# A change to a kernel

A Trainium2 kernel in raw Bass. Each change is traced through the code before it is run; then its result is given, and at the end why.

## The inputs

From the reference program:

~~~python
D_MODEL = 2048
BATCH = 1
SEQ = 256
DEPTH = 2
HEAD_DIM = 128
N_HEADS = D_MODEL // HEAD_DIM
D_MIX = N_HEADS * HEAD_DIM
FOX_HEADS = N_HEADS // 2
NSA_HEADS = N_HEADS - FOX_HEADS
NSA_KV_HEADS = 2
NSA_GROUP = NSA_HEADS // NSA_KV_HEADS
CMP_BLOCK = 32
CMP_STRIDE = 16
SEL_BLOCK = 64
SEL_TOPK = 16
WINDOW = 512
Q_BLOCK = 128
SEL_Q_CHUNK = 16
D_FF = 5632
CONV_WIDTH = 3
ROPE_THETA = 10000.0
FORGET_BIAS_INIT = 3.0
FORCE_BONUS = 1000.0
NEG_INF = -1e30
TINY = 1e-30
EPS = 1e-6
D_IN = 3 * FOX_HEADS * HEAD_DIM + FOX_HEADS + NSA_HEADS * HEAD_DIM + 6 * NSA_KV_HEADS * HEAD_DIM + 3 * NSA_HEADS
kernel_name = "hymba_fox_nsa_convffn_adaln"
_drawn_inputs = setup_inputs
def setup_inputs(seed: int = 0) -> dict:
    key = jax.random.key(seed)
    ks = jax.random.split(key, 20)
    f32 = jnp.float32
    nrm = lambda k, shape, sc: jax.random.normal(k, shape, f32) * sc
    L, D, HD = DEPTH, D_MODEL, HEAD_DIM
    return {
        "x": nrm(ks[0], (BATCH, SEQ, D), 1.0),
        "c": nrm(ks[1], (BATCH, D), 1.0),
        "attn_norm_g": 1.0 + nrm(ks[2], (L, D), 0.01),
        "ffn_norm_g": 1.0 + nrm(ks[3], (L, D), 0.01),
        "w_ada": nrm(ks[4], (L, D, 6 * D), 0.5 * D ** -0.5),
        "b_ada": nrm(ks[5], (L, 6 * D), 0.01),
        "w_in": nrm(ks[6], (L, D, D_IN), D ** -0.5),
        "b_fgate": FORGET_BIAS_INIT + nrm(ks[7], (L, FOX_HEADS), 0.5),
        "cmp_pos_k": nrm(ks[8], (L, CMP_BLOCK, HD), 0.02),
        "cmp_pos_v": nrm(ks[9], (L, CMP_BLOCK, HD), 0.02),
        "w_cmp1_k": nrm(ks[10], (L, CMP_BLOCK * HD, HD), (CMP_BLOCK * HD) ** -0.5),
        "w_cmp2_k": nrm(ks[11], (L, HD, HD), HD ** -0.5),
        "w_cmp1_v": nrm(ks[12], (L, CMP_BLOCK * HD, HD), (CMP_BLOCK * HD) ** -0.5),
        "w_cmp2_v": nrm(ks[13], (L, HD, HD), HD ** -0.5),
        "w_out": nrm(ks[14], (L, D_MIX, D), D_MIX ** -0.5),
        "w_up": nrm(ks[15], (L, D, 2 * D_FF), D ** -0.5),
        "conv_w": nrm(ks[16], (L, CONV_WIDTH, 2 * D_FF), CONV_WIDTH ** -0.5),
        "conv_b": nrm(ks[17], (L, 2 * D_FF), 0.01),
        "w_down": nrm(ks[18], (L, D_FF, D), D_FF ** -0.5),
        "final_norm_g": 1.0 + nrm(ks[19], (D,), 0.01),
    }
def setup_inputs(seed=0):
    import zlib
    import numpy as np
    out = dict(_drawn_inputs(seed))
    spreads = {}
    factors = {'attn_norm_g': 8.0,
     'ffn_norm_g': 8.0,
     'b_ada': 3.967,
     'cmp_pos_k': 8.0,
     'cmp_pos_v': 30.48,
     'conv_b': 8.0,
     'final_norm_g': 34.213}
    for name, (base, spread) in spreads.items():
        noise = np.random.default_rng([zlib.crc32(name.encode()), seed]).standard_normal(out[name].shape)
        drawn = base * np.exp(spread * noise) if base else spread * noise
        out[name] = __import__('jax').numpy.asarray(drawn.astype(out[name].dtype))
    for name, factor in factors.items():
        out[name] = (out[name] * factor).astype(out[name].dtype)
    return out
~~~

## The kernel

This version passes the check below. Parts that the changes do not touch are left out, as marked.

~~~python
from contextlib import ExitStack
import numpy as np
import concourse.bass as bass
from concourse import mybir
ALU = mybir.AluOpType
ACT = mybir.ActivationFunctionType
AX = mybir.AxisListType
F32 = mybir.dt.float32
F32R = mybir.dt.float32r
P = 128
D = 2048
T = 256
TB = T // P
KT = D // P
DEPTH = 2
HD = 128
FOX = 8
NSA = 8
KV = 2
GROUP = NSA // KV
# ... lines 21 to 24 left out
FF0 = 3 * FOX * HD
CB, CS = 32, 16
NC = (T - CB) // CS + 1
# ... lines 28 to 32 left out
ZQ, ZK, ZV = 0, FOX, 2 * FOX
ZNQ = 3 * FOX
ZKC, ZVC, ZKS, ZVS, ZKW, ZVW = (ZNQ + NSA + KV * n for n in range(6))
ZT = ZNQ + NSA + 6 * KV
SLOTS = 4
ASLOTS = 4
# ... lines 39 to 44 stand in the diff
V_BF = V_CB + 2 * FT
V_L = V_BF + FOX
# ... lines 47 to 52 left out
C_NEG = C_ID + P
C_TRI = C_NEG + P
# ... lines 55 to 59 left out
C_N = C_SEL + FOX
def constants():
# ... lines 62 to 71 left out
    half = HD // 2
# ... lines 73 to 77 left out
    for h in range(FOX):
        c[h, C_SEL + h] = 1.0
# ... lines 80 to 86 stand in the diff
        self.groups, self.ktiles, self.first_group = groups, ktiles, first_group
        self.first_chunk = first_chunk
        self.after, self.hands_on = after, False
        if after:
            after.hands_on = True
        self.m_per = sum(x[0] == "M" for x in items)
# ... lines 93 to 111 stand in the diff
        x = Phase(name, layer, iters, items, first_chunk=chunk, **k)
        chunk += x.chunks * iters
        ph.append(x)
        return x
# ... lines 116 to 134 stand in the diff
    for x in ph:
# ... lines 136 to 158 left out
        at = self.base + self.k if self.i is None else self.i * self.per + (self.base + self.k)
# ... lines 160 to 171 left out
def trunk(nc, xT, par, pos, consts, w_ada, w_in, w_cmp1_k, w_cmp1_v, w_cmp2_k, w_cmp2_v,
          w_out, w_up, w_down, out):
    phases, kinds = plan()
    nm = [0]
# ... lines 176 to 182 stand in the diff
        return next(x for x in phases if x.name == name and x.layer == l)
    with ExitStack() as ctx:
        at = [(nc.sbuf_base + 31) // 32 * 32]
        def place(name, shape, dt=F32, offset=None):
            size = int(np.prod(shape[1:])) * 4
            if offset is None:
                offset = at[0]
                at[0] += (size + 31) // 32 * 32
            return nc.alloc_sbuf_tensor_at(name, shape, dt, offset=offset)
# ... lines 192 to 197 left out
        raw = place("raw", [P, SLOTS, 4, 512])
        wlo = place("wlo", [P, SLOTS, 4, 512], F32R, offset=ring)
# ... lines 200 to 205 stand in the diff
        ada_raw = place("ada_raw", [P, ASLOTS, 512])
# ... lines 207 to 225 left out
        c_sb = inside("c_sb", [P, C_N])
# ... lines 227 to 233 left out
        w2 = inside("w2", [P, 2, P])
# ... lines 235 to 242 left out
        lf = inside("lf", [P, TB, FOX])
        ln1 = inside("ln1", [P, TB, FOX])
        gel = inside("gel", [P, KV * NC])
        kcT = inside("kcT", [P, KV * NC])
        vc = inside("vc", [P, KV, P])
# ... lines 248 to 255 left out
        xb = place("xb", [P, 2, CB, KV * NC], offset=arena + ZK * T * 4)
# ... lines 257 to 264 left out
        ps = ctx.enter_context(nc.psum_tensor("ps", [P, 8, 512], F32))
        sem = {}
        def S(name):
            if name not in sem:
                sem[name] = ctx.enter_context(nc.semaphore(name))
            return sem[name]
        full = [S(f"slot_full{n}") for n in range(SLOTS)]
        ada_full = [S(f"ada_full{n}") for n in range(ASLOTS)]
# ... lines 273 to 279 stand in the diff
        conv_y, conv_done, silu_done, prod_done, acthi, act_ready = (
# ... lines 281 to 285 left out
        x_done, cact_ready, ones_ready = S("x_done"), S("cact_ready"), S("ones_ready")
        dve_own, act_own, pool_own = S("dve_own"), S("act_own"), S("pool_own")
        xsq_ready, xhi_ready, xlo_ready, ext_sum, lg_ready, eg_ready, lf_ready, cum_ready, bias_ready = (
            S(n) for n in ("xsq_ready", "xhi_ready", "xlo_ready", "ext_sum", "lg_ready", "eg_ready", "lf_ready",
                           "cum_ready", "bias_ready"))
        xb_ready, gel_ready, cmp_ready, cmpc_ready, vsw_t, vsw_ready = (
            S(n) for n in ("xb_ready", "gel_ready", "cmp_ready", "cmpc_ready",
                           "vsw_t", "vsw_ready"))
# ... lines 294 to 296 left out
        pt_ready, ptc_ready, pv_ready, ohi_ready, o_done = (
            S(n) for n in ("pt_ready", "ptc_ready", "pv_ready", "ohi_ready", "o_done"))
# ... lines 299 to 302 left out
        def rows(w, k0, kn):
            return w[k0 * P:(k0 + kn) * P, :].rearrange("(k p) n -> p k n", p=P)
        def tiles_out(x, i=None):
            n = x.iters if i is None else i
            return n * (4 * x.groups) + (BANKS + 4 * x.g0)
        def n_of(l, n):
            return (NSA + FOX) * l + n
        block = ctx.enter_context(nc.Block())
        @block.sync
        def _(sp):
# ... lines 313 to 326 stand in the diff
                l = x.layer
# ... lines 328 to 330 left out
                if kind == "P":
                    return rows(w_ada, 4 * q, 4)[:, :, bass.ds(i * 512, 512)]
# ... lines 333 to 340 stand in the diff
                if x.name == "down":
                    return rows(w_down[l], k0, kn)[:, :, bass.ds(i * 512, 512)]
                return [rows(w_up[l], k0, kn)[:, :, bass.ds(i * 512 + (g * 256 + v * FF), 256)] for v in range(2)]
            def stream(x, i):
                for posn, item in enumerate(y for y in x.items if y[0] != "A"):
# ... lines 346 to 356 left out
                    for d_, s_ in parts:
                        sp.dma_start(d_, s_).then_inc(full[slot], 16)
            sp.dma_start(par_sb[:], par).then_inc(par_loaded, 16)
            sp.dma_start(x_sb[:], xT).then_inc(x_loaded, 16)
            for x in phases:
# ... lines 362 to 368 stand in the diff
                    sp.dma_start(c_sb[:], consts).then_inc(ext_loaded, 16)
                    sp.dma_start(w2[:, 0, :], w_cmp2_k[l]).then_inc(ext_loaded, 16)
                    sp.dma_start(w2[:, 1, :], w_cmp2_v[l]).then_inc(ext_loaded, 16)
                    sp.dma_start(pos_sb[:], pos[l]).then_inc(ext_loaded, 16)
                    sp.dma_start(wx[:, :, 0:FOX], rows(w_in[l], 0, KT)[:, :, FF0:FF0 + FOX]).then_inc(ext_loaded, 16)
                    sp.dma_start(wx[:, :, FOX:32], rows(w_in[l], 0, KT)[:, :, NG0:D_IN]).then_inc(ext_loaded, 16)
# ... lines 375 to 380 left out
        def ring_pos(x, posn):
            return sum(y[0] != "A" for y in x.items[:posn])
        def arrived(eng, x, i, posn):
            per, n = x.r_per // SLOTS, ring_pos(x, posn)
            eng.wait_ge(full[n % SLOTS], i * (32 * per) + 32 * (x.s0 // SLOTS + n // SLOTS + 1))
# ... lines 386 to 392 stand in the diff
            return sum(y[0] == "M" for y in x.items[:posn])
        def m_index(x, i, posn):
            return i * x.m_per + (x.m0 + sum(y[0] == "M" for y in x.items[:posn]))
        def a_index(x, i, posn):
            return i * x.a_per + (x.a0 + tiles_of_ada(x.items[:posn]))
# ... lines 398 to 403 stand in the diff
                slot, high = ring_pos(x, posn) % SLOTS, m_pos(x, posn) % HSLOTS
                pe.wait_ge(lo_ready, m + 1)
                if x.name == "outn":
# ... lines 407 to 413 stand in the diff
                first, last = q == 0, q == len(x.ktiles) - 1
                k0, kn = sum(x.ktiles[:q]), x.ktiles[q]
                rhs = {"down": actb, "outn": ob}.get(x.name, hb)
                for b in range(BANKS):
                    if first:
                        pe.wait_ge(bank_free, i * (4 * x.groups) + (4 * (x.g0 + g) + b + 1))
                    for k in range(kn):
# ... lines 421 to 423 left out
                        mm = pe.matmul(ps[:, b, T:2 * T], wlo[:, slot, k, w], rhs[:, k0 + k, 0:T],
                                       start=False, stop=last and k == kn - 1)
# ... lines 426 to 450 stand in the diff
                    repeat(pe, 0, x.iters, body)
            def norm(n):
                if n:
                    pe.wait_ge(sq_added, BANKS + KT * n)
# ... lines 455 to 459 left out
            def prelude(l, step):
                if step == 0:
                    pe.wait_ge(xlo_ready, l + 1)
                    for tb in range(TB):
                        for k in range(KT):
# ... lines 465 to 467 left out
                            pe.matmul(dst, hi, wxhi[:, k, :], start=k == 0, stop=False)
# ... lines 469 to 513 stand in the diff
                    diag = tb == kb
                    mm = pe.matmul(dst, q[:, tb * P:(tb + 1) * P], keys[:, kb * P:(kb + 1) * P],
                                   start=True, stop=not (left is not None or diag))
                    if left is not None:
                        mm = pe.matmul(dst, left[0:40, tb * P:(tb + 1) * P], right[0:40, kb * P:(kb + 1) * P],
# ... lines 519 to 522 left out
            def nsa_scores(l, i, j):
                n = i * 2 + j
                if j == 0 and isinstance(i, int):
                    pe.wait_ge(cmpc_ready, 2 * l + 2)
                    pe.wait_ge(vsw_ready, l + 1)
                    pe.wait_ge(bias_ready, l + 1)
                else:
                    pe.wait_ge(p_ready, n + n_of(l, 0))
                pe.wait_ge(stage_ready, n + (NSA * l + 1))
                for tb in range(TB):
                    pe.matmul(ps[:, 5, T + P + tb * 16:T + P + tb * 16 + NC], qn[:, j, tb * P:(tb + 1) * P],
                              kcT[:, j * NC:(j + 1) * NC], start=True, stop=True)
                scores(5, qn[:, j], z[:, ZKS + j, :], n)
                scores(6, qn[:, j], z[:, ZKW + j, :], n).then_inc(s_ready, 1)
            def turn_cs(l, i, j):
                n = i * 2 + j
                pe.wait_ge(pn_ready, n + n_of(l, 1))
                if l or not (isinstance(n, int) and n == 0):
                    pe.wait_ge(ptc_ready, n * 2 + 24 * l)
                for tb in range(TB):
                    pe.transpose(ps[:, 4, tb * P:(tb + 1) * P], prc[:, tb, :], ident)
                for m in range(2):
                    mm = pe.transpose(ps[:, 4, (m + 2) * P:(m + 3) * P], pr[:, j, 0, m * P:(m + 1) * P], ident)
                mm.then_inc(pt_ready, 1)
            def turn_sw(l, i, j):
                pe.wait_ge(ptc_ready, (i * 2 + j) * 2 + (24 * l + 1))
                pe.transpose(ps[:, 4, 0:P], pr[:, j, 0, 2 * P:3 * P], ident)
                for m in range(3):
                    mm = pe.transpose(ps[:, 4, (m + 1) * P:(m + 2) * P], pr[:, j, 1, m * P:(m + 1) * P], ident)
                mm.then_inc(pt_ready, 1)
            def nsa_values(l, i, j):
                n = i * 2 + j
                pe.wait_ge(ptc_ready, n * 2 + (24 * l + 2))
# ... lines 556 to 563 stand in the diff
                    pe.matmul(ps[:, 7, P:T], v[:, 1, :], t[:, T:3 * P], start=False, stop=False)
                    mm = pe.matmul(ps[:, 7, 0:T], v[:, 0, :], t[:, 0:T], start=False, stop=u == 1)
                mm.then_inc(pv_ready, 1)
            def nsa_heads(l, i, step):
                later = not (isinstance(i, int) and i == 0)
                if step == 0:
# ... lines 570 to 572 left out
                    nsa_scores(l, i, 0)
# ... lines 574 to 583 stand in the diff
                pe.wait_ge(r_ready, FOX * l + h + 1)
                pe.wait_ge(p_ready, n_of(l, NSA + max(h - 1, 0)))
                pe.transpose(ps[:, 5 + h % 2, 3 * P:4 * P], z[:, ZV + h, 0:P], ident)
                scores(5 + h % 2, z[:, ZQ + h, :], z[:, ZK + h, :], h, Lb, Rb[:, h % 2, :]).then_inc(s_ready, 1)
            def fox_turn(l, h):
                pe.wait_ge(pn_ready, n_of(l, NSA + h + 1))
# ... lines 590 to 605 left out
            for l in range(DEPTH):
# ... lines 607 to 614 stand in the diff
                turn_cs(l, last, 1)
# ... lines 616 to 626 left out
        def _(act):
# ... lines 628 to 638 left out
            def early(x):
                for posn in early_steps(x):
                    split_hi(x, 0, posn)
# ... lines 642 to 689 left out
            def run(x, beside=None):
                def body(i, first):
                    for posn, item in enumerate(x.items):
                        if item[0] == "M":
                            if not (first and posn in early_steps(x)):
                                split_hi(x, i, posn)
                            _, g, q = item
                            if q < 4 and g:
                                evac(x, i, g - 1, q)
                            elif q < 4 and not first:
                                evac(x, i - 1, x.groups - 1, q)
                            elif q < 4 and x.after:
                                evac(x.after, x.after.iters - 1, x.after.groups - 1, q)
                            if beside:
                                beside(i, m_pos(x, posn))
                if x.m_per:
                    body(0, True)
                    repeat(act, 1, x.iters, lambda i: body(i, False))
                    if not x.hands_on:
                        for stage in range(4):
                            evac(x, x.iters - 1, x.groups - 1, stage)
            def norm(n):
# ... lines 712 to 721 left out
                for q in range(4):
# ... lines 723 to 730 left out
                    if not final:
                        act.wait_ge(hh_ready, 4 * n + q + 1)
# ... lines 733 to 739 stand in the diff
                    act.activation(wxhi[:], wx[:], ACT.Copy).then_inc(xhi_ready, 1)
                elif step == 2:
                    act.wait_ge(lg_ready, l + 1)
                    own(act.activation(ln1[:], lg[:, :, 0:FOX], ACT.Abs))
# ... lines 744 to 756 stand in the diff
                    a.then_inc(vsw_ready, 1)
# ... lines 758 to 760 left out
            def nsa_exp(l, i, j):
                act.wait_ge(nb_ready, i * 2 + n_of(l, j + 1))
# ... lines 763 to 816 left out
            def fox_high(l, h):
                act.wait_ge(pv_ready, n_of(l, NSA + h + 1))
                act.activation(hb[:, h, 0:T], ps[:, 7, 0:T], ACT.Copy).then_inc(ohi_ready, 1)
            def fox_heads(l, step):
                for lag, part in ((4, fox_copy), (2, fox_exp), (5, fox_high)):
                    if 0 <= step - lag < FOX:
# ... lines 823 to 830 stand in the diff
                    nsa_heads(l, GROUP, step)
# ... lines 832 to 837 left out
                norm(2 * l + 1)
# ... lines 839 to 845 stand in the diff
            own = Chain(dve, dve_own)
            dve.sem_inc(bank_free, BANKS)
# ... lines 848 to 853 stand in the diff
                kn = x.ktiles[x.items[posn][2]]
                slot, high = ring_pos(x, posn) % SLOTS, m_pos(x, posn) % HSLOTS
                dve.wait_ge(hi_ready, m_index(x, i, posn) + 1)
                dve.tensor_tensor(wlo[:, slot, 0:kn, :], raw[:, slot, 0:kn, :],
                                  whi[:, high, 0:kn, :].bitcast(F32), ALU.subtract).then_inc(lo_ready, 1)
            def early(x):
                for posn in early_steps(x):
                    split_lo(x, 0, posn)
            def ada_step(x, i, posn):
                kind, _, kt = x.items[posn]
                if kind == "A":
                    n = sum(y[0] == "A" for y in x.items[:posn])
                    slot, per = n % ASLOTS, x.b_per // ASLOTS
                    dve.wait_ge(ada_full[slot], i * (16 * per) + 16 * (x.b0 // ASLOTS + n // ASLOTS + 1))
# ... lines 868 to 874 stand in the diff
                        a = dve.tensor_scalar(acc[:], tile, c, None, ALU.mult)
                    else:
                        dve.wait_ge(ada_used, a_index(x, i, posn) + n)
                        a = dve.scalar_tensor_tensor(out=acc[:], in0=tile, scalar=c, in1=acc[:],
                                                     op0=ALU.mult, op1=ALU.add)
                    a.then_inc(ada_used, 1)
            def ada_out(x, i, c):
# ... lines 882 to 884 left out
                dve.tensor_tensor(mod[:, bass.ds(col, 4)], ps[:, 7, 0:4],
                                  par_sb[:, bass.ds(col + V_BA, 4)], ALU.add).then_inc(mod_ready, 1)
                dve.wait_ge(mod_ready, i * x.chunks + (first + 1))
            def out_plain(x, i, g, stage):
                l = x.layer
                if stage == 0:
                    for b in range(BANKS):
# ... lines 892 to 899 stand in the diff
                            own(dve.tensor_tensor(evb[:, b, :], ps[:, b, 0:T], evb[:, b, :], ALU.add))
                            gate_ = mod[:, bass.ds(tile + (6 * KT * l + (M_GF if x.name == "down" else M_GA)), 1)]
                            xt = flat(x_sb[:, bass.ds(tile, 1), :])
                            dve.scalar_tensor_tensor(out=xt, in0=evb[:, b, :], scalar=gate_, in1=xt,
                                                     op0=ALU.mult, op1=ALU.add).then_inc(bank_free, 1)
# ... lines 905 to 946 left out
            def run(x, beside=None, waits=0):
                def body(i, first):
                    pending = step = None
                    for posn, item in enumerate(x.items):
                        if item[0] == "M":
# ... lines 952 to 956 left out
                            _, g, q = item
# ... lines 958 to 961 left out
                            elif q < 4 and x.after:
# ... lines 963 to 973 stand in the diff
                                pending = (i, item[1])
# ... lines 975 to 992 left out
            def norm(n):
# ... lines 994 to 1008 left out
                if n == 0:
# ... lines 1010 to 1016 stand in the diff
                    low(n, 3)
# ... lines 1018 to 1031 left out
            def rope(t0, n):
                zz = z[:, t0:t0 + n, :]
                half = HD // 2
                for a, b in ((0, half), (half, 0)):
                    sin = c_sb[b:b + half, C_SIN:C_SIN + T].unsqueeze(1).broadcast_to([half, n, T])
                    last = dve.tensor_tensor(rtmp[a:a + half, 0:n, :], z[b:b + half, t0:t0 + n, :], sin, ALU.mult)
                    own(last)
                cos = c_sb[:, C_COS:C_COS + T].unsqueeze(1).broadcast_to([P, n, T])
                own(dve.tensor_tensor(zz, zz, cos, ALU.mult))
                own(dve.tensor_tensor(zz, zz, rtmp[:, 0:n, :], ALU.add))
# ... lines 1042 to 1051 left out
            def prelude(l, step, after):
                if after:
                    return
# ... lines 1055 to 1073 stand in the diff
                    own(dve.reciprocal(gate[:], gate[:]))
# ... lines 1075 to 1097 stand in the diff
                s = ps[:, 5, T + P:T + P + 32].rearrange("p (t n) -> p t n", t=TB)[:, :, 0:NC]
                own(dve.tensor_tensor(sc[:, :, 0:NC], s, cneg, ALU.add))
# ... lines 1100 to 1157 left out
            def fox_low(l, h):
                dve.wait_ge(ohi_ready, n_of(l, NSA + h + 1))
                dve.tensor_tensor(hb[:, h, T:2 * T], ps[:, 7, 0:T], hb[:, h, 0:T].bitcast(F32), ALU.subtract)\
                   .then_inc(o_done, 1)
            def fox_heads(l, step, after):
                for lag, part in ((2, fox_scale), (5, fox_low)) if after else ((0, fox_right), (2, fox_top)):
                    if 0 <= step - lag < FOX:
# ... lines 1165 to 1172 stand in the diff
                    nsa_heads(l, GROUP, step, False)
# ... lines 1174 to 1180 left out
                dve.wait_ge(bank_free, tiles_out(phase("outf", l)))
# ... lines 1182 to 1186 left out
                run(phase("down", l))
# ... lines 1188 to 1194 stand in the diff
            own = Chain(pool, pool_own)
            def load_ada(x):
                def one(i, n):
                    c = x.first_chunk + n // KT
                    if not (isinstance(i, int) and x.b0 + i * x.b_per + n < ASLOTS):
                        pool.wait_ge(ada_used, i * x.a_per + (x.a0 + n - ASLOTS + 1))
# ... lines 1201 to 1210 left out
            def loads(l, *names):
                for name in names:
                    load_ada(phase(name, l))
            for l in range(DEPTH):
                if l:
                    pool.wait_ge(x_done, 2 * l)
                own(pool.memset(Lb[:], 0.0))
# ... lines 1218 to 1224 stand in the diff
    import concourse.bacc as _bacc
# ... lines 1226 to 1254 left out
    args = [nc.dram_tensor(k, v.shape, _mybir.dt.from_np(v.dtype), kind="ExternalInput").ap()
            for k, v in arrays.items()]
    args.append(nc.dram_tensor("out_T", _OUT, _mybir.dt.float32, kind="ExternalOutput").ap())
# ... lines 1258 to 1261 left out
~~~

## The check

Each version is built for the chip and then run in the instruction-level simulator with its race detector on. The run must end, and the outputs must be finite and agree with the reference within bounds. A version can fail by a data race, a semaphore race, a deadlock, NaN or inf, wrong values, a read of memory that it has not written, or a refusal by the build. The simulator fills memory that was never written with NaN and refuses most reads of bytes that still belong to an earlier tile. The race detector takes semaphore waits and drains, with what follows from them, as order. Queue order serves between TensorE's matmuls and transposes, except in the row-tile case below; on another engine it does not order a compute instruction's write after an earlier compute instruction's read, whatever the distance. It also counts as data races, when nothing orders them, two engines on one PSUM bank and 32-partition quadrant, reads included; two matmuls from different row tiles of one tiling mode into one bank and quadrant; and two Pool instructions in which different Q7 cores both read or both write the same 16 partitions, the cores being counted from each operand's start partition. A wait on an engine's compute instruction covers its earlier compute instructions. Most reads of SBUF or PSUM bytes last written under another tensor's name are refused, padding included.

## Change 1, to the kernel above

~~~diff
--- before.py
+++ after.py
@@ -39,6 +39,7 @@
 HSLOTS = 2
 BANKS = 4
 CHUNKS = 6 * D // 512
+HIDDEN = (2, 4, 6, 7)
 V_GA, V_GF = 0, KT
 V_CW = 2 * KT
 V_CB = V_CW + 2 * FT * 3
@@ -80,7 +81,7 @@
         c[32 + h, C_SEL + h] = 1.0
     return c
 def tiles_of_ada(items):
-    return sum({"A": 1, "P": 4}.get(x[0], 0) for x in items)
+    return sum({"A": 1, "P": 2}.get(x[0], 0) for x in items)
 class Phase:
     def __init__(self, name, layer, iters, items, groups=0, ktiles=(), first_group=0, after=None, first_chunk=0):
         self.name, self.layer, self.iters, self.items = name, layer, iters, items
@@ -93,19 +94,20 @@
         self.b_per = sum(x[0] == "A" for x in items)
         self.r_per = len(items) - self.b_per
         self.a_per = tiles_of_ada(items)
-        self.chunks = self.a_per // KT
-def weave(groups, steps, adas):
+        self.chunks = self.b_per // KT + sum(x[0] == "P" for x in items) // (KT // 4)
+def weave(groups, steps, adas=()):
     out, a = [], 0
-    for g in range(groups):
-        for q in range(steps):
-            out.append(("M", g, q))
-            for _ in range(adas):
-                out.append(("A", a // KT, a % KT))
-                a += 1
+    for n in range(groups * steps):
+        out.append(("M", n // steps, n % steps))
+        for _ in range(adas[n % len(adas)] if adas else 0):
+            out.append(("A", a // KT, a % KT))
+            a += 1
     return out
 def plan():
     four = (4, 4, 4, 4)
     down = (4,) * 8 + (3,) * 4
+    one = (5, 6, 5, 0)
+    half = (2, 3, 3, 2, 2, 2, 2, 0)
     ph, chunk = [], 0
     def add(name, layer, iters, items, **k):
         nonlocal chunk
@@ -116,19 +118,20 @@
     for l in range(DEPTH):
         if l == 0:
             add("pre", l, 8, [("P", 0, r) for r in range(KT // 4)])
-        nsa = add("nsa", l, 5, weave(1, 4, 4), groups=1, ktiles=four)
-        items = weave(2, 4, 4 if l else 2)
-        for q in (3, 1):
-            at = next(n for n, y in enumerate(items) if y == ("M", 0, q + 1) or (q == 3 and y == ("M", 1, 0)))
-            items[at:at] = [("W", 0, q - 1), ("W", 0, q)]
-        foxa = add("foxa", l, 1, items, groups=2, ktiles=four, after=nsa)
-        add("foxb", l, 4, weave(1, 4, 4), groups=1, ktiles=four, first_group=2, after=foxa)
-        add("outn", l, 2, weave(2, 2, 0), groups=2, ktiles=(4, 4))
-        add("outf", l, 2, weave(2, 2, 4), groups=2, ktiles=(4, 4))
-        up = add("up", l, 11, weave(2, 4, 0 if l else 2), groups=2, ktiles=four)
-        items = [y for q in range(12)
-                 for y in [("M", 0, q)] + [("A", 0, r) for r in range(4 * q // 3, 4 * (q + 1) // 3)]]
-        add("down", l, 4, items if l == 0 else weave(1, 12, 0), groups=1, ktiles=down, after=up)
+        nsaa = add("nsaa", l, 3, weave(1, 4, one), groups=1, ktiles=four)
+        items = weave(2, 4, one)
+        for n in range(3, -1, -1):
+            s = HIDDEN[n]
+            at = items.index(("M", s // 4, s % 4)) + 1
+            items.insert(at, ("W", 0, n))
+        nsab = add("nsab", l, 1, items, groups=2, ktiles=four, first_group=3, after=nsaa)
+        foxa = add("foxa", l, 1, weave(2, 4, one if l else half), groups=2, ktiles=four, after=nsab)
+        add("foxb", l, 4, weave(1, 4, one), groups=1, ktiles=four, first_group=2, after=foxa)
+        add("outn", l, 2, weave(2, 2), groups=2, ktiles=(4, 4))
+        add("outf", l, 2, weave(2, 2, one), groups=2, ktiles=(4, 4))
+        up = add("up", l, 11, weave(2, 4, () if l else (3, 2, 2, 3, 2, 2, 2, 0)), groups=2, ktiles=four)
+        add("down", l, 4, weave(1, 12, () if l else (2, 1, 1, 2, 1, 1, 2, 1, 2, 1, 2, 0)), groups=1, ktiles=down,
+            after=up)
     assert chunk == DEPTH * CHUNKS
     s = m = a = b = g = r = 0
     kinds = []
@@ -176,7 +179,7 @@
     nw = [0]
     na = [0]
     for k in kinds:
-        na.append(na[-1] + 4 * (k == "P"))
+        na.append(na[-1] + (k == "P"))
         nm.append(nm[-1] + (k == "M"))
         nw.append(nw[-1] + (k == "W"))
     def phase(name, l):
@@ -200,6 +203,7 @@
         par_sb = place("par_sb", [P, V_N])
         mod = place("mod", [P, DEPTH * 6 * KT])
         ones = place("ones", [P, P])
+        zeros = place("zeros", [P, 4])
         acc = place("acc", [P, 512])
         cact = place("cact", [P, KT])
         acol = place("acol", [P, KT])
@@ -273,7 +277,7 @@
         acol_ready, sq_added = S("acol_ready"), S("sq_added")
         x_loaded, par_loaded, ext_loaded = S("x_loaded"), S("par_loaded"), S("ext_loaded")
         stored = S("stored")
-        w_used, w1_used, ada_used = S("w_used"), S("w1_used"), S("ada_used")
+        w_used, w1_used, ada_used, pre_used = S("w_used"), S("w1_used"), S("ada_used"), S("pre_used")
         hi_ready, lo_ready = S("hi_ready"), S("lo_ready")
         ada_sum, mod_ready = S("ada_sum"), S("mod_ready")
         bank_full, half_out, bank_free = S("bank_full"), S("half_out"), S("bank_free")
@@ -313,14 +317,12 @@
             def slot_wait(s, i, x):
                 if s < SLOTS:
                     return
-                def need(s):
-                    old = s - SLOTS
-                    who, counts = {"M": (w_used, nm), "W": (w1_used, nw), "P": (ada_used, na)}[kinds[old]]
-                    return who, counts[old + 1]
+                who, counts = {"M": (w_used, nm), "W": (w1_used, nw), "P": (pre_used, na)}[kinds[s - SLOTS]]
+                c1 = counts[s - SLOTS + 1]
                 if isinstance(i, int):
-                    sp.wait_ge(*need(s))
+                    sp.wait_ge(who, c1)
                 else:
-                    (who, c1), (_, c2) = need(s), need(s + x.r_per)
+                    c2 = counts[s - SLOTS + x.r_per + 1]
                     sp.wait_ge(who, (i - 1) * (c2 - c1) + c1)
             def source(x, i, item):
                 kind, g, q = item
@@ -333,8 +335,8 @@
                 k0, kn = sum(x.ktiles[:q]), x.ktiles[q]
                 if x.name in ("foxa", "foxb"):
                     return rows(w_in[l], k0, kn)[:, :, bass.ds(i * (512 * x.groups) + (x.first_group + g) * 512, 512)]
-                if x.name == "nsa":
-                    return rows(w_in[l], k0, kn)[:, :, bass.ds(i * 512 + (FF0 + FOX), 512)]
+                if x.name in ("nsaa", "nsab"):
+                    return rows(w_in[l], k0, kn)[:, :, bass.ds(i * 512 + ((x.first_group + g) * 512 + FF0 + FOX), 512)]
                 if x.name in ("outn", "outf"):
                     return rows(w_out[l], k0 + (FOX if x.name == "outn" else 0), kn)[
                         :, :, bass.ds(i * (512 * x.groups) + g * 512, 512)]
@@ -362,7 +364,7 @@
                 if not x.r_per:
                     continue
                 stream(x, 0)
-                if x.name == "nsa":
+                if x.name == "nsaa":
                     l = x.layer
                     if l:
                         sp.wait_ge(x_done, 2 * l)
@@ -386,7 +388,7 @@
         def k_end(x, q):
             return sum(x.ktiles[:q + 1])
         def early_steps(x):
-            if x.name not in ("nsa", "outn", "outf", "up"):
+            if x.name not in ("nsaa", "outn", "outf", "up"):
                 return []
             return [n for n, y in enumerate(x.items) if y[0] == "M"][:HSLOTS]
         def m_pos(x, posn):
@@ -398,6 +400,7 @@
         @block.tensor
         def _(pe):
             pe.wait_ge(ones_ready, 1)
+            pe.wait_ge(cact_ready, 1)
             def main_step(x, i, posn):
                 _, g, q = x.items[posn]
                 m = m_index(x, i, posn)
@@ -407,7 +410,7 @@
                     pe.wait_ge(o_done, n_of(x.layer, NSA - 1 + q))
                 elif x.name == "outf":
                     pe.wait_ge(o_done, n_of(x.layer, NSA + k_end(x, q)))
-                if x.name in ("nsa", "up"):
+                if x.name in ("nsaa", "up"):
                     pe.wait_ge(h_ready, 4 * (2 * x.layer + (x.name == "up")) + q + 1)
                 if x.name == "down":
                     pe.wait_ge(act_ready, 1 + FT // 2 * x.layer + (sum(x.ktiles[:q + 1]) + 1) // 2)
@@ -426,25 +429,53 @@
                     if last and b < BANKS - 1:
                         mm.then_inc(bank_full, 1)
                 mm.then_inc(w_used, 1)
-            def ada_total(x, i, posn):
+            def ada_total(x, i, posn, start=True):
                 pe.wait_ge(ada_used, a_index(x, i, posn))
                 if x.name == "foxa":
                     pe.wait_ge(vsw_ready, x.layer + 1)
-                elif x.name == "foxb" and not isinstance(i, int):
-                    pe.wait_ge(o_done, i * 2 + n_of(x.layer, 0))
+                elif x.name == "foxb" and not (isinstance(i, int) and i == 0):
+                    pe.wait_ge(o_done, i * 2 + n_of(x.layer, -1))
                 for b in range(4):
-                    mm = pe.matmul(ps[:, 7, b:b + 1], acc[:, b * P:(b + 1) * P], ones[:, 0:1], start=True, stop=True)
+                    mm = pe.matmul(ps[:, 7, b:b + 1], acc[:, b * P:(b + 1) * P], ones[:, 0:1], start=start, stop=start)
+                if not start:
+                    mm = pe.matmul(ps[:, 7, 0:4], ones[:], zeros[:], start=False, stop=True)
                 mm.then_inc(ada_sum, 1)
+            def ada_half(x, i, posn):
+                r = x.items[posn][2]
+                arrived(pe, x, i, posn)
+                if r == 0:
+                    if not (isinstance(i, int) and i == 0):
+                        pe.wait_ge(mod_ready, i * x.chunks)
+                    pe.matmul(ps[:, 7, 0:4], ones[:], zeros[:], start=True, stop=False)
+                for k in (2, 3):
+                    if k == 3:
+                        pe.wait_ge(ada_used, a_index(x, i, posn + 1))
+                    for b in range(4):
+                        mm = pe.matmul(ps[:, 7, b:b + 1], raw[:, ring_pos(x, posn) % SLOTS, k, b * P:(b + 1) * P],
+                                       cact[:, 4 * r + k:4 * r + k + 1], start=False, stop=False)
+                mm.then_inc(pre_used, 1)
+            def chunk_ends(x, posn):
+                for n in range(posn + 1, len(x.items)):
+                    if x.items[n][0] == "M":
+                        return None
+                    if x.items[n][0] == "A" and x.items[n][2] == KT - 1:
+                        return n + 1
+                return None
             def run(x, after_step=None):
                 def body(i):
                     for posn, item in enumerate(x.items):
                         if item[0] == "M":
                             main_step(x, i, posn)
+                            end = chunk_ends(x, posn)
+                            if end:
+                                ada_total(x, i, end)
                             if after_step:
                                 after_step(i, m_pos(x, posn))
-                        elif item[0] == "A" and item[2] == KT - 1 or item[0] == "P" and item[2] == KT // 4 - 1:
-                            ada_total(x, i, posn + 1)
-                if after_step:
+                        elif item[0] == "P":
+                            ada_half(x, i, posn)
+                            if item[2] == KT // 4 - 1:
+                                ada_total(x, i, posn + 1, start=False)
+                if after_step or x.name == "pre":
                     body(0)
                     repeat(pe, 1, x.iters, body)
                 else:
@@ -469,45 +500,48 @@
                             pe.matmul(dst, hi, wxlo[:, k, :], start=False, stop=False)
                             mm = pe.matmul(dst, lo, wxhi[:, k, :], start=False, stop=k == KT - 1)
                     mm.then_inc(ext_sum, 1)
-                elif step in (1, 3):
-                    kind = step // 2
-                    if kind:
-                        pe.wait_ge(cmpc_ready, 2 * l + 1)
+                if step in HIDDEN:
+                    n = HIDDEN.index(step)
+                    kind, half = n // 2, n % 2
+                    if step == HIDDEN[2]:
+                        compressed(l, 0)
+                    x = phase("nsab", l)
+                    posn = x.items.index(("W", 0, n))
                     pe.wait_ge(xb_ready, 2 * l + kind + 1)
-                    for half in range(2):
-                        posn = phase("foxa", l).items.index(("W", 0, 2 * kind + half))
-                        slot = ring_pos(phase("foxa", l), posn) % SLOTS
-                        arrived(pe, phase("foxa", l), 0, posn)
-                        for j in range(16):
-                            w = raw[:, slot].rearrange("p k (j n) -> p (k j) n", n=P)[:, j, :]
-                            mm = pe.matmul(ps[:, 4, 0:KV * NC], w,
-                                           xb[:, kind, half * 16 + j, :],
-                                           start=half == 0 and j == 0, stop=half == 1 and j == 15)
-                        mm.then_inc(w1_used, 1)
-                    if kind == 1:
-                        pe.wait_ge(lf_ready, l + 1)
-                        for tb in range(TB):
-                            mm = pe.matmul(ps[0:FOX, 5, P:P + T], lf[:, tb, :],
-                                           c_sb[:, C_TRI + tb * T:C_TRI + (tb + 1) * T],
-                                           start=tb == 0, stop=tb == TB - 1)
-                        mm.then_inc(cum_ready, 1)
-                elif step == 2:
-                    pe.wait_ge(gel_ready, 2 * l + 1)
-                    pe.matmul(ps[:, 4, 0:KV * NC], w2[:, 0, :], gel[:], start=True, stop=True)\
-                      .then_inc(cmp_ready, 1)
-                    pe.wait_ge(bank_free, tiles_out(phase("nsa", l)))
+                    arrived(pe, x, 0, posn)
+                    for j in range(16):
+                        w = raw[:, ring_pos(x, posn) % SLOTS].rearrange("p k (j n) -> p (k j) n", n=P)[:, j, :]
+                        mm = pe.matmul(ps[:, 4, 0:KV * NC], w, xb[:, kind, half * 16 + j, :],
+                                       start=half == 0 and j == 0, stop=half == 1 and j == 15)
+                    mm.then_inc(w1_used, 1)
+                if step == 4:
+                    pe.wait_ge(lf_ready, l + 1)
+                    for tb in range(TB):
+                        mm = pe.matmul(ps[0:FOX, 5, P:P + T], lf[:, tb, :],
+                                       c_sb[:, C_TRI + tb * T:C_TRI + (tb + 1) * T],
+                                       start=tb == 0, stop=tb == TB - 1)
+                    mm.then_inc(cum_ready, 1)
+                if step == 9:
+                    compressed(l, 1)
+                if step == 10:
+                    pe.wait_ge(bank_free, tiles_out(phase("nsab", l)))
                     for n, tile in enumerate((ZVS, ZVW)):
                         for g in range(KV):
                             for tb in range(TB):
                                 dst = ps[:, 6 + n, (g * TB + tb) * P:(g * TB + tb + 1) * P]
                                 mm = pe.transpose(dst, z[:, tile + g, tb * P:(tb + 1) * P], ident)
                     mm.then_inc(vsw_t, 1)
-                elif step == 5:
-                    pe.wait_ge(gel_ready, 2 * l + 2)
+            def compressed(l, kind):
+                pe.wait_ge(gel_ready, 2 * l + kind + 1)
+                if kind == 0:
+                    pe.wait_ge(bias_ready, l + 1)
+                    mm = pe.matmul(ps[:, 5, 0:KV * NC], w2[:, 0, :], gel[:], start=True, stop=True)
+                else:
+                    pe.wait_ge(cmpc_ready, 2 * l + 1)
                     for g in range(KV):
-                        mm = pe.matmul(ps[0:NC, 4, g * P:(g + 1) * P], gel[:, g * NC:(g + 1) * NC],
+                        mm = pe.matmul(ps[0:NC, 5, g * P:(g + 1) * P], gel[:, g * NC:(g + 1) * NC],
                                        w2[:, 1, :], start=True, stop=True)
-                    mm.then_inc(cmp_ready, 1)
+                mm.then_inc(cmp_ready, 1)
             def scores(bank, q, keys, n, left=None, right=None):
                 for m, (tb, kb) in enumerate(((0, 0), (1, 0), (1, 1))):
                     dst = ps[:, bank, m * P:(m + 1) * P]
@@ -556,8 +590,9 @@
                 if l or not (isinstance(n, int) and n == 0):
                     pe.wait_ge(o_done, n + n_of(l, 0))
                 x = phase("foxb", l)
-                if j == 0:
-                    pe.wait_ge(mod_ready, i * x.chunks + (x.first_chunk + x.chunks))
+                if j == 1:
+                    pe.wait_ge(mod_ready, i * x.chunks + (x.first_chunk + 2 * x.chunks) if not isinstance(i, int)
+                               else x.first_chunk + min(i + 2, x.iters) * x.chunks)
                 pe.matmul(ps[:, 7, 0:T], vc[0:NC, j, :], ptc[0:NC, :], start=True, stop=False)
                 for u in range(2):
                     v, t = vsw[:, u, j], pt[:, u]
@@ -574,10 +609,10 @@
                 elif step == 1 and later:
                     turn_sw(l, i - 1, 1)
                 elif step == 2:
+                    turn_cs(l, i, 0)
+                    nsa_scores(l, i, 1)
                     if later:
                         nsa_values(l, i - 1, 1)
-                    turn_cs(l, i, 0)
-                    nsa_scores(l, i, 1)
                 elif step == 3:
                     turn_sw(l, i, 0)
             def fox_scores(l, h):
@@ -607,8 +642,9 @@
                 norm(2 * l)
                 if l == 0:
                     run(phase("pre", 0))
-                run(phase("nsa", l))
-                run(phase("foxa", l), lambda i, step: prelude(l, step))
+                run(phase("nsaa", l))
+                run(phase("nsab", l), lambda i, step: prelude(l, step))
+                run(phase("foxa", l), lambda i, step: prelude(l, 8 + step))
                 run(phase("foxb", l), lambda i, step: nsa_heads(l, i, step))
                 last = GROUP - 1
                 nsa_values(l, last, 0)
@@ -733,7 +769,7 @@
                         act.activation(hb[:, 4 * q:4 * q + 4, 0:T], nrm[:, 4 * q:4 * q + 4, :], ACT.Copy)\
                            .then_inc(hhi_ready, 1)
                     if n == 0 and q == 0:
-                        early(phase("nsa", 0))
+                        early(phase("nsaa", 0))
             def prelude(l, step):
                 if step == 0:
                     act.wait_ge(ext_loaded, EXT * (l + 1))
@@ -744,13 +780,13 @@
                     own(act.activation(ln1[:], ln1[:], ACT.Exp, scale=-1.0))
                     act.activation(eg[:, :, FOX:32], lg[:, :, FOX:32], ACT.Exp, scale=-1.0)
                     act.activation(ln1[:], ln1[:], ACT.Ln, bias=1.0).then_inc(eg_ready, 1)
-                elif step in (3, 5):
-                    kind = (step - 3) // 2
+                elif step in (6, 9):
+                    kind = int(step == 9)
                     act.wait_ge(w1_used, 4 * l + 2 * kind + 2)
                     if kind:
                         act.wait_ge(cmp_ready, 2 * l + 1)
                     act.activation(gel[:], ps[:, 4, 0:KV * NC], ACT.Gelu_apprx_tanh).then_inc(gel_ready, 1)
-                elif step == 4:
+                elif step == 12:
                     act.wait_ge(vsw_t, l + 1)
                     for n in range(2):
                         a = act.activation(vsw[:, n].rearrange("p g t d -> p (g t d)"), ps[:, 6 + n, :], ACT.Copy)
@@ -823,8 +859,9 @@
                         part(l, step - lag)
             for l in range(DEPTH):
                 norm(2 * l)
-                run(phase("nsa", l))
-                run(phase("foxa", l), lambda i, step: prelude(l, step))
+                run(phase("nsaa", l))
+                run(phase("nsab", l), lambda i, step: prelude(l, step))
+                run(phase("foxa", l), lambda i, step: prelude(l, 8 + step))
                 run(phase("foxb", l), lambda i, step: nsa_heads(l, i, step))
                 early(phase("outn", l))
                 for step in range(4):
@@ -839,7 +876,7 @@
                 run(phase("up", l))
                 run(phase("down", l))
                 if l + 1 < DEPTH:
-                    early(phase("nsa", l + 1))
+                    early(phase("nsaa", l + 1))
             norm(2 * DEPTH)
         @block.vector
         def _(dve):
@@ -848,6 +885,7 @@
             dve.sem_inc(conv_done, 1)
             dve.sem_inc(sq_added, BANKS)
             dve.sem_inc(act_ready, 1)
+            dve.memset(zeros[:], 0.0)
             dve.memset(ones[:], 1.0).then_inc(ones_ready, 1)
             dve.wait_ge(cact_ready, 1)
             def split_lo(x, i, posn):
@@ -868,7 +906,7 @@
                     tiles = [(kt, ada_raw[:, slot, :])]
                 else:
                     arrived(dve, x, i, posn)
-                    tiles = [(4 * kt + k, raw[:, ring_pos(x, posn) % SLOTS, k, :]) for k in range(4)]
+                    tiles = [(4 * kt + k, raw[:, ring_pos(x, posn) % SLOTS, k, :]) for k in range(2)]
                 for n, (k, tile) in enumerate(tiles):
                     c = cact[:, k:k + 1]
                     if k == 0:
@@ -892,8 +930,8 @@
                         n = i * (4 * x.groups) + (4 * (x.g0 + g) + b + 1)
                         dve.wait_ge(half_out, n)
                         tile = i * (4 * x.groups) + (4 * (x.first_group + g) + b)
-                        if x.name in ("nsa", "foxa", "foxb"):
-                            at_ = tile + (ZNQ if x.name == "nsa" else 0)
+                        if x.name in ("nsaa", "nsab", "foxa", "foxb"):
+                            at_ = tile + (ZNQ if x.name in ("nsaa", "nsab") else 0)
                             dve.tensor_tensor(flat(z[:, bass.ds(at_, 1), :]), ps[:, b, 0:T], evb[:, b, :], ALU.add)\
                                .then_inc(bank_free, 1)
                         else:
@@ -963,11 +1001,11 @@
                                 evac(x.after, x.after.iters - 1, x.after.groups - 1, q)
                             if first and g == 0 and q == len(x.ktiles) - 1 and x.name in ("outf", "down"):
                                 own(dve.memset(ssum[:], 0.0))
-                            if beside:
-                                beside(i, step, False)
                             if pending:
                                 ada_out(x, *pending)
                                 pending = None
+                            if beside:
+                                beside(i, step, False)
                         elif item[0] == "A":
                             ada_step(x, i, posn)
                             if item[2] == KT - 1:
@@ -1010,7 +1048,7 @@
                     run(phase("pre", 0))
                     column_scale(0)
                     low(n, 0)
-                    early(phase("nsa", 0))
+                    early(phase("nsaa", 0))
                     low(n, 1)
                     low(n, 2)
                 if not final:
@@ -1055,19 +1093,17 @@
                 if step == 0:
                     dve.wait_ge(xhi_ready, l + 1)
                     dve.tensor_tensor(wxlo[:], wx[:], wxhi[:].bitcast(F32), ALU.subtract).then_inc(xlo_ready, 1)
-                    dve.wait_ge(bank_free, tiles_out(phase("nsa", l)))
+                    dve.wait_ge(bank_free, tiles_out(phase("nsaa", l)))
                     rope(ZKC, KV)
+                elif step == 1:
                     blocks(0, l)
-                elif step == 1:
                     blocks(1, l)
-                    rope(ZKS, KV)
                 elif step == 2:
                     dve.wait_ge(ext_sum, l + 1)
                     e = ps[:, 5, 0:64].rearrange("p (t n) -> p t n", t=TB)
                     bf = par_sb[:, l * V_L + V_BF:l * V_L + V_BF + FOX].unsqueeze(1).broadcast_to([P, TB, FOX])
                     dve.tensor_tensor(lg[:, :, 0:FOX], e[:, :, 0:FOX], bf, ALU.add)
                     dve.tensor_scalar(lg[:, :, FOX:32], e[:, :, FOX:32], 1.0, None, ALU.mult).then_inc(lg_ready, 1)
-                    rope(ZKW, KV)
                 elif step == 3:
                     dve.wait_ge(eg_ready, l + 1)
                     own(dve.tensor_scalar(gate[:], eg[:, :, FOX:32], 1.0, None, ALU.add))
@@ -1075,23 +1111,28 @@
                     own(dve.tensor_scalar(lf[:], lg[:, :, 0:FOX], 0.0, ROOT, ALU.min, ALU.mult))
                     dve.scalar_tensor_tensor(out=lf[:], in0=ln1[:], scalar=-ROOT, in1=lf[:], op0=ALU.mult, op1=ALU.add)\
                        .then_inc(lf_ready, 1)
-                elif step == 4:
-                    dve.wait_ge(cmp_ready, 2 * l + 1)
-                    dve.tensor_copy(kcT[:], ps[:, 4, 0:KV * NC]).then_inc(cmpc_ready, 1)
-                    rope(ZNQ, GROUP)
-                elif step == 5:
+                elif step in (4, 5, 7, 8):
+                    rope(ZNQ + 2 * (4, 5, 7, 8).index(step), 2)
+                elif step == 6:
                     dve.wait_ge(cum_ready, l + 1)
                     dve.wait_ge(zero_ready, l + 1)
                     cum = ps[0:FOX, 5, P:P + T]
                     own(dve.tensor_scalar(Rall[0:FOX, :], cum, -1.0, None, ALU.mult))
                     dve.tensor_scalar(Lb[32:32 + FOX, :], cum, 1.0, None, ALU.mult).then_inc(bias_ready, 1)
-                elif step == 6:
-                    rope(ZNQ + GROUP, GROUP)
+                elif step == 9:
+                    dve.wait_ge(cmp_ready, 2 * l + 1)
+                    dve.tensor_copy(kcT[:], ps[:, 5, 0:KV * NC]).then_inc(cmpc_ready, 1)
+                elif step == 10:
+                    dve.wait_ge(bank_free, tiles_out(phase("nsab", l)))
+                    rope(ZKS, KV)
+                elif step == 11:
+                    dve.wait_ge(cmp_ready, 2 * l + 2)
+                    dve.tensor_copy(vc[0:NC].rearrange("p g d -> p (g d)"), ps[0:NC, 5, 0:KV * P])\
+                       .then_inc(cmpc_ready, 1)
+                elif step == 12:
+                    rope(ZKW, KV)
                     dve.sem_inc(rope_ready, 1)
-                elif step == 7:
-                    dve.wait_ge(cmp_ready, 2 * l + 2)
-                    dve.tensor_copy(vc[0:NC].rearrange("p g d -> p (g d)"), ps[0:NC, 4, 0:KV * P])\
-                       .then_inc(cmpc_ready, 1)
+                elif step == 13:
                     own(dve.memset(prc[:], 0.0))
             def nsa_top(l, i, j):
                 dve.wait_ge(s_ready, i * 2 + n_of(l, j + 1))
@@ -1165,8 +1206,9 @@
                         part(l, step - lag)
             for l in range(DEPTH):
                 norm(2 * l)
-                run(phase("nsa", l))
-                run(phase("foxa", l), lambda i, step, after: prelude(l, step, after))
+                run(phase("nsaa", l))
+                run(phase("nsab", l), lambda i, step, after: prelude(l, step, after))
+                run(phase("foxa", l), lambda i, step, after: prelude(l, 8 + step, after))
                 run(phase("foxb", l), lambda i, step, after: nsa_heads(l, i, step, after), 14)
                 early(phase("outn", l))
                 for step in range(4):
@@ -1188,7 +1230,7 @@
                 dve.wait_ge(bank_free, tiles_out(phase("down", l)))
                 dve.sem_inc(x_done, 1)
                 if l + 1 < DEPTH:
-                    early(phase("nsa", l + 1))
+                    early(phase("nsaa", l + 1))
             norm(2 * DEPTH)
         @block.gpsimd
         def _(pool):
@@ -1218,7 +1260,7 @@
                 own(pool.memset(Rall[:], 0.0))
                 pool.memset(Lb[0:FOX, :], 1.0)
                 pool.memset(Rall[32:32 + FOX, :], 1.0).then_inc(zero_ready, 1)
-                loads(l, "nsa", "foxa", "foxb", "outn", "outf", "up", "down")
+                loads(l, "nsaa", "nsab", "foxa", "foxb", "outn", "outf", "up", "down")
 _OUT = (P, KT, T)
 def kernel(**inputs):
     import numpy as _np
~~~

### Trace

1. Hunks in order.
- `HIDDEN = (2, 4, 6, 7)`: new step list for the hidden compression work.
- `tiles_of_ada`: "P" counts 2 instead of 4; feeds `a_per`, `a0` and `ada_used` indices.
- `chunks`, `weave`: per-step counts of A items; the "A" item moves to uneven patterns.
- `plan`: `nsa` splits into `nsaa` (3 iterations) and `nsab` (1, two groups); the W items move into `nsab`; `foxa` uses `one if l else half`.
- `na`, `zeros`, `pre_used`: new counter, an SBUF tile [128, 4], a semaphore.
- `slot_wait`, `source`, `early_steps`: names and the P slot's owner.
- PE: `ada_total` gains `start`; `ada_half`, `chunk_ends` are new; `run` issues `ada_total` right after `main_step`, before `after_step`.
- PE prelude: steps renumbered 0 to 15; `compressed` writes bank 5.
- `nsa_values`, `nsa_heads`: `mod_ready` wait moved to j == 1, order at step 2 changed.
- ACT, DVE, Pool: same renumbering, the `pre` tiles k = 0, 1 only on DVE, `ada_out` before `beside`.

2. Chunk accounting. Layer 0: pre 8, nsaa 3, nsab 2 (32 A items), foxa 1 (`half` sums to 16), foxb 4, outf 2, up 11×1, down 4×1. Up's pattern 3+2+2+3+2+2+2 is 16; down's twelve counts sum to 16. Total 35. Layer 1: 3+2+2+4+2 = 13. The sum is 48, and `DEPTH * CHUNKS` = 2×24 = 48. The assertion holds.

3. The `pre` phase. Does the raw slot get reused too early? DVE does two tiles per P, PE does k = 2, 3. For k = 3 PE runs `pe.wait_ge(ada_used, a_index(x, i, posn + 1))`, so both DVE reads have finished when the last matmul's `pre_used` fires. Sync waits `pre_used` with `na` counting one per P. That count matches.

4. Bank 7 in `pre`. For r == 0 a zero matmul with start=True over columns 0:4 clears the bits and sets those columns; later matmuls have start=False and accumulate. Between chunks, `mod_ready >= i * x.chunks` orders the previous DVE read, with `chunks` = 0 + 4//4 = 1. `zeros` is memset by DVE before `ones`, and `ones_ready` is awaited at the head of PE; a wait on an engine's compute instruction covers its earlier compute instructions. `cact_ready` is awaited there too. Nothing is unordered or unwritten.

5. Tile indices after the split. `nsaa` gives 12 tiles from ZNQ = 24: eight queries, ZKC, ZVC. `nsab` with first_group 3 gives tiles 36 to 43: ZKS, ZVS, ZKW, ZVW. DVE step 0 waits `tiles_out(nsaa)` before `rope(ZKC, KV)`, and step 10 waits `tiles_out(nsab)` before `rope(ZKS, KV)`. The sets needed are the sets awaited.

6. Prelude on `nsab`, by hand. PE step 0 gives `ext_sum`; DVE step 2 gives `lg_ready`; ACT step 2 gives `eg_ready`; DVE step 3 gives `lf_ready`; PE step 4 gives `cum_ready`; DVE step 6 gives `bias_ready`, which PE awaits in `compressed(l, 0)` at step 6. DVE step 6 needs only `cum_ready` and `zero_ready`, so PE can proceed. W halves run at steps 2 and 4 for k, 6 and 7 for v. `gel_ready` is awaited before PE rewrites bank 4 at step 6, so ACT's read of bank 4 has ended. Bank 5's cum read by DVE is ordered by `bias_ready`, and kcT's by `cmpc_ready` before the v matmul. This part runs.

7. `ada_total` in `nsab`. Pattern `one` = (5, 6, 5, 0): chunk ends after steps 2 and 6. At step 2 PE waits `ada_used` for A items that DVE does after its prelude step 2, which needs `ext_sum` from PE step 0, already issued. At step 6 DVE's prelude step needs `cum_ready` from PE step 4, already issued. No cycle for this phase, because `ada_total` there has no further wait.

8. `ada_total` in `foxa`, layer 0. Does the extra wait `pe.wait_ge(vsw_ready, x.layer + 1)` come after what feeds it? `half` = (2, 3, 3, 2, 2, 2, 2, 0) has running sums 2, 5, 8, 10, 12, 14, 16, so the only chunk end follows M step 6. PE issues `vsw_t` at prelude step 10, which is foxa step 2 through `prelude(l, 8 + step)`. ACT's step 12 (foxa step 4) waits `vsw_t >= 1` and increments `vsw_ready`. PE then meets the wait at step 6, after both. Layer 0 passes this point.

9. `foxa`, layer 1. The pattern is now `one`, over eight steps: 5, 6, 5, 0, 5, 6, 5, 0. A items 0 to 4 follow M step 0, 5 to 10 follow step 1, 11 to 15 follow step 2. So `chunk_ends` at M(0, 2) walks the five A items, finds `x.items[n][2] == KT - 1`, and returns a position. PE's `body` then does, in this order: `main_step(x, i, posn)`, `ada_total(x, i, end)`, `after_step(i, 2)`, the last being `prelude(1, 10)`.

10. The wait in that `ada_total` is `vsw_ready >= 2`. The printed increment is `a.then_inc(vsw_ready, 1)`, in the ACT branch `elif step == 12`, outside the `for n in range(2)` loop, so one per layer. After layer 0 it stands at 1. Layer 1's increment sits behind `act.wait_ge(vsw_t, l + 1)`, that is `vsw_t >= 2`.

11. Who raises `vsw_t` to 2? Only `mm.then_inc(vsw_t, 1)` under PE `step == 10`, the V transposes. In layer 1 that is `after_step` of foxa step 2, which stands behind the blocked `ada_total` in PE's own instruction stream. PE waits for ACT, ACT waits for `vsw_t`, and `vsw_t` is issued by PE later. The cycle PE → ACT → PE closes.

12. Could something loosen it? TensorE can pull a weight load ahead, but the Trainium skill's TensorE page says MATMULs start and complete in program order, and a semaphore wait holds the sequencer in any case. The `vsw_ready` semaphore has no head start in the printed `sem_inc` lines, and `nsa_scores` waits the same `l + 1`, consistent with a base of zero. In the kernel before the change, `vsw_t` came at prelude step 2 and the chunk ended after step 3, so the wait followed its source; moving the transposes to step 10 and the chunk end to step 2 with `ada_total` ahead of `after_step` inverts that.

13. Remaining places. In `foxb` the `o_done` wait with `n_of(x.layer, -1)` and the `mod_ready` wait at j == 1 change the order on bank 7; `ada_out` precedes `beside` on DVE, so the sums are read before the step's NSA work. Lines 570 to 583 are partly left out, so this order is not checked fully; no certain conflict shows. For the pattern `one`, step 3 has no A item, so DVE runs the pending `ada_out` at step 3's M before the next chunk's first A, and PE's next `ada_total` follows `ada_used` past it; the bank 7 read is covered.

14. Weighing. The layer 0 stream appears sound on the printed lines. The layer 1 foxa wait is certain on every schedule: PE blocks at foxa step 2 on `vsw_ready >= 2` before issuing the transposes that lead to it. The forecast is a deadlock in the second layer.

Verdict before the run: it deadlocks (chance of passing: 3 in 100).

### Result

The version deadlocked.

~~~text
DeadlockException: Deadlock detected!
simulate(): machine quiescent with 41 timeline(s) still parked — deadlock:
  core 0 I-13032: parked on SemWait { wait: SyncWait { sync_type: semaphore, id: 120, ant_name: Some("ada_sum"), wait_mode: sem_ge_imm, wait_value: Some(41), wait_reg: None }, receive_overhead_ns: 7 }
  core 0 I-15766: parked on SemWait { wait: SyncWait { sync_type: semaphore, id: 116, ant_name: Some("ada_used"), wait_mode: sem_ge_imm, wait_value: Some(593), wait_reg: None }, receive_overhead_ns: 8 }
  core 0 I-5185: parked on SemWait { wait: SyncWait { sync_type: semaphore, id: 160, ant_name: Some("vsw_ready"), wait_mode: sem_ge_imm, wait_value: Some(2), wait_reg: None }, receive_overhead_ns: 29 }
~~~

## Trying a fix

Steps 9 to 11 found it. I-5185, parked on `vsw_ready` 2, is PE's wait in layer 1 `foxa`; I-13032 (`ada_sum` 41) and I-15766 (`ada_used` 593) likely are DVE and Pool behind it. The first chunk must end after M step 3.

~~~diff
--- before.py
+++ after.py
@@ -126,5 +126,5 @@
             items.insert(at, ("W", 0, n))
         nsab = add("nsab", l, 1, items, groups=2, ktiles=four, first_group=3, after=nsaa)
-        foxa = add("foxa", l, 1, weave(2, 4, one if l else half), groups=2, ktiles=four, after=nsab)
+        foxa = add("foxa", l, 1, weave(2, 4, (5, 6, 4, 1, 5, 6, 5, 0) if l else half), groups=2, ktiles=four, after=nsab)
         add("foxb", l, 4, weave(1, 4, one), groups=1, ktiles=four, first_group=2, after=foxa)
         add("outn", l, 2, weave(2, 2), groups=2, ktiles=(4, 4))
~~~

Layer 1's chunk end moves to M step 3, so PE issues the transposes first. ACT's step 12 needs main step 3 at most, already issued before `ada_total`. The pattern still sums to 32, so chunks and `ada_used` totals stay. DVE reads the first sum at M step 4, before the next A item. The left-out waits of ACT's evacuation and a race that the deadlock hid are the remaining risks. Chance of passing: 77 in 100.

The patched version passed the check.

The pass confirms the cure: the wait cycle is gone, under the simulator; the patched version was not run on a chip. The wait stays. What is given up is the pattern `one` in layer 1's `foxa`, with no A item after its M step 3. "must end after M step 3" is too strong: skipping the wait for that chunk and ordering bank 7 otherwise would also serve. The forecast's "needs main step 3 at most" guessed at left-out ACT lines.

## Why change 1 failed

The rule is from the code: an engine cannot pass its own wait to reach the increment behind it. Before the change, the transposes came at prelude step 2 and the layer 1 chunk ended after step 3, so their increment was already issued when PE met the wait. A chip would hang too; the debugging page names an unsatisfiable set of semaphore waits as a cause.

The trace in hindsight. Steps 9 to 11 decided it, and they hold. Step 1 is wrong on a detail that changes nothing: `na` is not a new counter, it only counts one per P instead of four. Step 2's total of 48 fits the parked `ada_sum` 41, the first chunk of layer 1's `foxa` after 40. Step 12 counts "moving the transposes to step 10" among what inverted the order. That is only a new number: prelude step 10 is `foxa` M step 2, where the transposes already stood. What changed is that the chunk end went from M step 3 to M step 2, with `ada_total` ahead of `after_step`. Step 13 left `foxb` open on left-out lines. The patched version's pass shows no fault there under the simulator, and settles nothing about the chip. That step's close, "the bank 7 read is covered", is false for layer 1's `foxa` as the change left it: it looked only at the next `ada_total`, and no printed wait holds the step 10 transposes into bank 7 until DVE has read the chunk's sums. The stopped run never reached them. In the patched version the transposes come before that chunk's sum, and the `vsw_ready` wait keeps the sum behind ACT's read of them.

To carry over. When a change moves a wait or what feeds it, or reorders a waiting helper and the per-step callback, list for each phase and layer which step meets the wait. Then follow its increment back through the other engines: nothing in that chain may stand behind the wait on its own queue. Do it for every pattern: here layer 0's `half` was safe and layer 1's `one` was not.
